# A change to a kernel

A Trainium2 kernel in Tile. Each change is traced through the code before it is run; then its result is given, and at the end why.

## The inputs

From the reference program:

~~~python
D_MODEL = 1024
BATCH = 1
SEQ = 512
DEPTH = 1
CHUNK = 64
D_MIX = D_MODEL
D_LRU = D_MIX // 2
D_SGU = D_MIX - D_LRU
LRU_HEADS = 8
LRU_HEAD_DIM = D_LRU // LRU_HEADS
CONV_WIDTH = 4
LRU_C = 8.0
SGU_HEADS = 8
SGU_HEAD_DIM = D_SGU // SGU_HEADS
SGU_BLOCK = 128
N_GROUPS = 4
EXPERTS_PER_GROUP = 8
N_EXPERTS = N_GROUPS * EXPERTS_PER_GROUP
TOP_K = 2
D_EXPERT = D_MODEL // 2
MOE_BLOCK = 512
EPS = 1e-6
kernel_name = "hybrid_rglru_gmlp_hmoe_block"
_drawn_inputs = setup_inputs
def setup_inputs(seed: int = 0) -> dict:
    key = jax.random.key(seed)
    ks = jax.random.split(key, 32)
    f32 = jnp.float32
    L = DEPTH
    nrm = lambda k, shape, scale: jax.random.normal(k, shape, f32) * scale
    gain = lambda k, shape: 1.0 + 0.01 * jax.random.normal(k, shape, f32)
    base = jax.random.uniform(ks[10], (L, D_LRU), f32, 0.9, 0.999) ** (1.0 / LRU_C)
    lru_lambda = jnp.log(base) - jnp.log1p(-base)
    return {
        "x": nrm(ks[0], (BATCH, SEQ, D_MODEL), 1.0),
        "c": nrm(ks[1], (BATCH, D_MODEL), 1.0),
        "ada_w": nrm(ks[2], (L, D_MODEL, 6 * D_MODEL), D_MODEL ** -0.5),
        "ada_b": nrm(ks[3], (L, 6 * D_MODEL), 0.01),
        "norm1_g": gain(ks[4], (L, D_MODEL)),
        "w_in": nrm(ks[5], (L, D_MODEL, 2 * D_MIX), D_MODEL ** -0.5),
        "conv_w": nrm(ks[6], (L, CONV_WIDTH, D_LRU), CONV_WIDTH ** -0.5),
        "conv_b": nrm(ks[7], (L, D_LRU), 0.01),
        "gate_a_w": nrm(ks[8], (L, LRU_HEADS, LRU_HEAD_DIM, LRU_HEAD_DIM), LRU_HEAD_DIM ** -0.5),
        "gate_a_b": nrm(ks[9], (L, D_LRU), 0.01),
        "gate_i_w": nrm(ks[11], (L, LRU_HEADS, LRU_HEAD_DIM, LRU_HEAD_DIM), LRU_HEAD_DIM ** -0.5),
        "gate_i_b": nrm(ks[12], (L, D_LRU), 0.01),
        "lru_lambda": lru_lambda,
        "sgu_ln_g": gain(ks[13], (L, D_SGU)),
        "sgu_ln_b": nrm(ks[14], (L, D_SGU), 0.01),
        "sgu_w": nrm(ks[15], (L, SGU_HEADS, SGU_BLOCK, SGU_BLOCK), SGU_BLOCK ** -0.5),
        "sgu_b": gain(ks[16], (L, SGU_HEADS, SGU_BLOCK)),
        "w_out": nrm(ks[17], (L, D_MIX, D_MODEL), D_MIX ** -0.5),
        "norm2_g": gain(ks[18], (L, D_MODEL)),
        "router_group_w": nrm(ks[19], (L, D_MODEL, N_GROUPS), D_MODEL ** -0.5),
        "router_group_b": nrm(ks[20], (L, N_GROUPS), 0.01),
        "router_expert_w": nrm(ks[21], (L, D_MODEL, N_EXPERTS), D_MODEL ** -0.5),
        "router_expert_b": nrm(ks[22], (L, N_EXPERTS), 0.01),
        "expert_w1": nrm(ks[23], (L, N_EXPERTS, D_MODEL, D_EXPERT), D_MODEL ** -0.5),
        "expert_w3": nrm(ks[24], (L, N_EXPERTS, D_MODEL, D_EXPERT), D_MODEL ** -0.5),
        "expert_w2": nrm(ks[25], (L, N_EXPERTS, D_EXPERT, D_MODEL), D_EXPERT ** -0.5),
        "final_g": gain(ks[26], (D_MODEL,)),
    }
def setup_inputs(seed=0):
    import zlib
    import numpy as np
    out = dict(_drawn_inputs(seed))
    spreads = {}
    factors = {'norm1_g': 12.86,
     'conv_b': 28.624,
     'gate_a_b': 64.0,
     'gate_i_b': 195.792,
     'sgu_ln_g': 200.0,
     'sgu_ln_b': 200.0,
     'sgu_b': 64.0,
     'norm2_g': 35.219,
     'router_group_b': 29.417,
     'router_expert_b': 118.173,
     'final_g': 164.374}
    for name, (base, spread) in spreads.items():
        noise = np.random.default_rng([zlib.crc32(name.encode()), seed]).standard_normal(out[name].shape)
        drawn = base * np.exp(spread * noise) if base else spread * noise
        out[name] = __import__('jax').numpy.asarray(drawn.astype(out[name].dtype))
    for name, factor in factors.items():
        out[name] = (out[name] * factor).astype(out[name].dtype)
    return out
~~~

## The kernel

This version passes the check below.

~~~python
import numpy as np
import concourse.bass as bass
import concourse.tile as tile
from concourse import mybir
from concourse._compat import with_exitstack
from contextlib import ExitStack
F32 = mybir.dt.float32
F32R = mybir.dt.float32r
BF = mybir.dt.bfloat16
I32 = mybir.dt.int32
AF = mybir.ActivationFunctionType
OP = mybir.AluOpType
AX = mybir.AxisListType
P = 128
S, D, KD = 512, 1024, 8
NT = S // P
E, F, FC = 32, 512, 4
SLOT = 64
NP = E // 2
OVER_AT = 5
NOVER = S * 2 // (SLOT + 1)
WP, WQ = 5, 2
EPS = 1e-6
@with_exitstack
def trunk(ctx, tc, a, out):
    nc = tc.nc
    sync, act, pool, dve, pe = nc.sync, nc.scalar, nc.gpsimd, nc.vector, nc.tensor
    ctx.enter_context(tc.manual_schedule(engines={mybir.EngineType.SP}))
    const = ctx.enter_context(tc.tile_pool(name="const", bufs=1))
    wp = ctx.enter_context(tc.tile_pool(name="wp", bufs=WP))
    small = ctx.enter_context(tc.tile_pool(name="small", bufs=2))
    psum = ctx.enter_context(tc.tile_pool(name="psum", bufs=2, space=bass.MemoryType.PSUM))
    ft = ctx.enter_context(tc.tile_pool(name="ft", bufs=2))
    front = ctx.enter_context(ExitStack())
    fp = front.enter_context(tc.tile_pool(name="fp", bufs=1))
    mixer = ctx.enter_context(ExitStack())
    fa = mixer.enter_context(tc.tile_pool(name="fa", bufs=1, side="right"))
    ring = ["h", "y", "c"]
    turn = [0]
    def bank(tag=None, shape=(P, 512), dt=F32):
        if tag is None:
            tag = ring[turn[0] % 3]
            turn[0] += 1
        return psum.tile(list(shape), dt, name=tag)
    def wtile(shape):
        return wp.tile(list(shape), F32, name="w8")
    def w8r():
        return ft.tile([P, 2, 2, 512], F32R, name="w8r", bufs=4)
    def t4(shape):
        return ft.tile(list(shape), F32, name="w8r", bufs=4)
    def t2(shape):
        return ft.tile(list(shape), F32, name="t2", bufs=6)
    def l8(dt=F32):
        return const.tile([P, 4, S], dt, name="l8", bufs=5)
    def split(hi, lo, src):
        act.activation(hi, src, AF.Copy)
        dve.tensor_tensor(lo, src, hi.bitcast(F32), op=OP.subtract)
    def three(o, w, x, first, last):
        pe.matmul(o, w[0], x[0], start=first, stop=False)
        pe.matmul(o, w[1], x[0], start=False, stop=False)
        pe.matmul(o, w[0], x[1], start=False, stop=last)
    def rep(v, n):
        return v.rearrange("p (a o) -> p a o", o=1).to_broadcast([P, v.shape[1], n])
    off = {}
    rows = []
    def load_rows(q, tile_, items):
        n = 0
        for name, ap in items:
            ap = ap.rearrange("(k p) -> k p", p=P)
            k = ap.shape[0]
            q.dma_start(tile_[n:n + k], ap)
            off[name] = n
            n += k
        return n
    rows_a = fa.tile([P, P], F32, name="rows_a")
    rows_b = fa.tile([P, P], F32, name="rows_b")
    pool.memset(rows_a, 0.0)
    pool.memset(rows_b, 0.0)
    load_rows(act, rows_a, (("c", a["c"][0]), ("g1n", a["norm1_g"][0]), ("g2n", a["norm2_g"][0]),
                            ("ada", a["ada_b"][0])))
    x2 = const.tile([P, NT, D], F32, name="x2")
    xv = a["x"][0].rearrange("(t p) d -> p t d", p=P)
    for t in range(NT):
        sync.dma_start(x2[:, t, :], xv[:, t, :])
    jp = fa.tile([P, P], F32, name="jp")
    pool.iota(jp, pattern=[[1, P]], base=0, channel_multiplier=-1, allow_small_or_imprecise_dtypes=True)
    ident = const.tile([P, P], F32, name="ident")
    dve.tensor_scalar(ident, jp, 0.0, None, op0=OP.is_equal)
    load_rows(pool, rows_b, (("gab", a["gate_a_b"][0]), ("gib", a["gate_i_b"][0]), ("cb", a["conv_b"][0]),
                             ("lam", a["lru_lambda"][0]), ("lng", a["sgu_ln_g"][0]), ("lnb", a["sgu_ln_b"][0]),
                             ("cw", a["conv_w"][0].rearrange("t f -> (t f)"))))
    class Ada:
        def __init__(self, pieces):
            self.pieces = pieces
        def load(self):
            n = len(self.pieces)
            step = (self.pieces[1] - self.pieces[0]) if n > 1 else 0
            w = a["ada_w"][0]
            self.w = []
            for kk in range(2):
                t = wtile((P, 4, 512))
                for q in range(n):
                    f = 512 // n
                    sync.dma_start(t[:, :, q * f:(q + 1) * f],
                                   w.rearrange("(k p) f -> p k f", p=P)[:, 4 * kk:4 * kk + 4,
                                                                       self.pieces[q]:self.pieces[q] + f])
                self.w.append(t)
        def mm(self):
            self.ps = bank("m")
            for k in range(KD):
                j = k % 4
                pe.matmul(self.ps[32 * j:32 * j + 32], crep[:, k, :], self.w[k // 4][:, j, :],
                          start=(k < 4), stop=(k >= 4), tile_position=(0, 32 * j))
            self.m = t2((P, 512))
            act.activation(self.m, self.ps, AF.Copy)
        def columns(self):
            ps = bank("m", (P, 4))
            for q in range(4):
                pe.matmul(ps[:, q:q + 1], self.m[:, q * P:(q + 1) * P], quad[:, 0:1], start=True, stop=True)
            return ps
        def row(self, t):
            ps = bank("m")
            pe.matmul(ps, quad, self.m, start=True, stop=True)
            dve.tensor_tensor(t, ps, t, op=OP.add)
    class Block:
        def __init__(self, src):
            self.src, self.raw, self.r = src, [], []
        def load(self, kk):
            raw = wtile((P, 4, 512))
            sync.dma_start(raw, self.src[:, 4 * kk:4 * kk + 4, :])
            self.raw.append(raw)
        def split(self, k):
            raw = self.raw[k // 4][:, k % 4]
            if k % 2 == 0:
                self.parts = w8r()
            hi, lo = self.parts[:, k % 2, 0], self.parts[:, k % 2, 1]
            split(hi, lo, raw)
            self.r.append((hi, lo))
    unit = [Ada((256 * q, 1024 + 256 * q)) for q in range(4)]
    unit += [Ada((2048,)), Ada((2560,))]
    unit += [Ada((3072 + 256 * q, 4096 + 256 * q)) for q in range(4)]
    unit += [Ada((5120,)), Ada((5632,))]
    w_in = a["w_in"][0].rearrange("(k p) f -> p k f", p=P)
    w_out = a["w_out"][0].rearrange("(k p) f -> p k f", p=P)
    b_xr, b_gr, b_u, b_v = [Block(w_in[:, :, 512 * i:512 * i + 512]) for i in range(4)]
    b_o = [Block(w_out[:, :, 512 * i:512 * i + 512]) for i in range(2)]
    unit[0].load()
    b_xr.load(0)
    for q in range(1, 4):
        unit[q].load()
    b_xr.load(1)
    def spread(t, ap):
        sync.dma_start(t, bass.AP(tensor=ap.tensor, offset=ap.offset, ap=[[0, P], [1, t.shape[1]]]))
    sbb = fa.tile([P, 4, P], F32, name="sbb")
    src = a["sgu_b"][0].rearrange("(c h) i -> h c i", h=2)
    for h in range(2):
        s = src[h]
        sync.dma_start(sbb[64 * h:64 * h + 64],
                       bass.AP(tensor=s.tensor, offset=s.offset, ap=[[0, 64]] + [list(q) for q in s.ap]))
    for kk in range(2):
        b_v.load(kk)
    gw = []
    for name in ("gate_a_w", "gate_i_w"):
        t = fa.tile([P, 4, P], F32, name=name)
        pool.memset(t, 0.0)
        src = a[name][0].rearrange("(c h) d e -> h d c e", h=2)
        for h in range(2):
            sync.dma_start(t[64 * h:64 * h + 64, :, 64 * h:64 * h + 64], src[h])
        gw.append(t)
    g1b = fp.tile([P, D], F32, name="g1b")
    spread(g1b, a["ada_b"][0, 2048:3072])
    unit[4].load()
    unit[5].load()
    for kk in range(2):
        b_gr.load(kk)
    unit[6].load()
    unit[7].load()
    for kk in range(2):
        b_u.load(kk)
    unit[8].load()
    unit[9].load()
    wr = fp.tile([P, KD, 36], F32, name="wr")
    sync.dma_start(wr[:, :, 0:4], a["router_group_w"][0].rearrange("(k p) g -> p k g", p=P))
    sync.dma_start(wr[:, :, 4:36], a["router_expert_w"][0].rearrange("(k p) g -> p k g", p=P))
    rb = fp.tile([P, 36], F32, name="rb")
    spread(rb[:, 0:4], a["router_group_b"][0])
    spread(rb[:, 4:36], a["router_expert_b"][0])
    g2b = const.tile([P, D], F32, name="g2b")
    spread(g2b, a["ada_b"][0, 5120:6144])
    for kk in range(2):
        b_o[0].load(kk)
    unit[10].load()
    unit[11].load()
    for kk in range(2):
        b_o[1].load(kk)
    identr = const.tile([P, P], F32R, name="identr")
    dve.tensor_copy(identr, ident)
    before = fp.tile([P, P], BF, name="before")
    dve.tensor_scalar(before, jp, 0.0, None, op0=OP.is_gt)
    ones = fp.tile([P, P], BF, name="ones")
    dve.memset(ones, 1.0)
    onesf = fa.tile([P, 64], F32, name="onesf")
    dve.memset(onesf, 1.0)
    pidx = fa.tile([P, P], F32, name="pidx")
    pool.iota(pidx, pattern=[[0, P]], base=0, channel_multiplier=1, allow_small_or_imprecise_dtypes=True)
    slot = const.tile([P, P], F32, name="slot")
    pool.iota(slot, pattern=[[1, P]], base=1, channel_multiplier=0, allow_small_or_imprecise_dtypes=True)
    desc = const.tile([P, E], F32, name="desc")
    pool.iota(desc, pattern=[[-1, E]], base=E, channel_multiplier=0, allow_small_or_imprecise_dtypes=True)
    half = const.tile([P, 4], F32, name="half")
    for c in range(4):
        dve.tensor_scalar(half[:, c:c + 1], pidx[:, :1], 64.0, None, op0=OP.is_ge if c % 2 else OP.is_lt)
    quad = fp.tile([P, P], F32, name="quad")
    dve.tensor_scalar(quad, pidx, 0.0, None, op0=OP.is_equal)
    for j in range(1, 4):
        dve.scalar_tensor_tensor(quad, pidx, 32.0 * j, quad, op0=OP.is_equal, op1=OP.add)
    def rstd_of(ms):
        n = ms.shape[1]
        v = small.tile([P, n], F32, name=f"rs_v{n}")
        r = small.tile([P, n], F32, name=f"rs_r{n}")
        t = small.tile([P, n], F32, name=f"rs_t{n}")
        dve.tensor_scalar(v, ms, EPS, None, op0=OP.add)
        act.activation(t, v, AF.Sqrt)
        dve.reciprocal(r, t)
        dve.tensor_tensor(t, r, r, op=OP.mult)
        dve.tensor_tensor(t, t, v, op=OP.mult)
        dve.tensor_scalar(t, t, -0.5, 1.5, op0=OP.mult, op1=OP.add)
        dve.tensor_tensor(r, r, t, op=OP.mult)
        return r
    cols_a = const.tile([P, P], F32, name="cols_a")
    cols_b = fa.tile([P, P], F32, name="cols_b")
    pt = bank(shape=(P, P))
    pe.transpose(pt, rows_a, ident)
    dve.tensor_copy(cols_a, pt)
    cond = fp.tile([P, KD], F32, name="cond")
    act.activation(cond, cols_a[:, 0:KD], AF.Silu)
    crep = fp.tile([P, KD, 32], F32, name="crep")
    dve.tensor_copy(crep, rep(cond, 32))
    def ca(name, k, n=1):
        return cols_a[:, off[name] + k:off[name] + k + n]
    def cb_(name, k):
        return cols_b[:, off[name] + k:off[name] + k + 1]
    ss = fp.tile([P, NT], F32, name="ss")
    xns = [t4((P, D)) for t in range(NT)]
    for t in range(NT):
        act.activation(xns[t], x2[:, t, :], AF.Square, scale=1.0 / 32.0, accum_out=ss[:, t:t + 1])
    sw = t4((P, 8, P))
    pool.dma_start(sw, a["sgu_w"][0].rearrange("h i j -> i h j"))
    r1 = rstd_of(ss)
    hl = const.tile([P, KD, S], F32R, name="b16l")
    hh = const.tile([P, KD, S], F32R, name="b16h")
    hT = [l8(), l8()]
    for t in range(NT):
        dve.tensor_scalar(xns[t], x2[:, t, :], r1[:, t:t + 1], None, op0=OP.mult)
        for kk in range(2):
            pt = bank(shape=(P, 4, P))
            for q in range(4):
                pe.transpose(pt[:, q, :], xns[t][:, (4 * kk + q) * P:(4 * kk + q + 1) * P], ident)
            act.activation(hT[kk][:, :, t * P:(t + 1) * P], pt, AF.Copy)
    s1 = const.tile([P, 2, KD], F32, name="s1")
    s2c = const.tile([P, 2, KD], F32, name="s2c")
    def modulate(u, q, s, gain, bias):
        ps = u.columns()
        t = small.tile([P, 2], F32, name="modt")
        dve.tensor_tensor(s[:, 1, 2 * q:2 * q + 2], ps[:, 0:2], ca("ada", bias + 2 * q, 2), op=OP.add)
        dve.scalar_tensor_tensor(t, ps[:, 2:4], 1.0, ca("ada", bias + 8 + 2 * q, 2), op0=OP.add, op1=OP.add)
        dve.tensor_tensor(s[:, 0, 2 * q:2 * q + 2], t, ca(gain, 2 * q, 2), op=OP.mult)
    def normed(k):
        h = hT[k // 4][:, k % 4, :]
        dve.tensor_scalar(h, h, s1[:, 0, k:k + 1], s1[:, 1, k:k + 1], op0=OP.mult, op1=OP.add)
        split(hh[:, k, :], hl[:, k, :], h)
    flat = [(b, k) for b in (b_xr, b_v, b_gr, b_u, b_o[0], b_o[1]) for k in range(KD)]
    done = [0]
    def split_to(n):
        while done[0] < min(n, len(flat)):
            b, k = flat[done[0]]
            b.split(k)
            done[0] += 1
    def proj_step(b, k, ps):
        w, x = b.r[k], (hh[:, k, :], hl[:, k, :])
        for c in range(4):
            sl = slice(c * P, (c + 1) * P)
            if b is b_v:
                three(ps[c], (x[0][:, sl], x[1][:, sl]), w, k == 0, k == KD - 1)
            else:
                three(ps[c], (w[0][:, sl], w[1][:, sl]), x, k == 0, k == KD - 1)
    def banks4():
        return [bank() for c in range(4)]
    ps = banks4()
    for q in range(4):
        unit[q].mm()
        modulate(unit[q], q, s1, "g1n", 0)
        normed(2 * q)
        normed(2 * q + 1)
        split_to(2 * q + 2)
        if q == 0:
            pt = bank("m", (P, P))
            pe.transpose(pt, rows_b, ident)
            dve.tensor_copy(cols_b, pt)
        else:
            proj_step(b_xr, 2 * q - 2, ps)
            proj_step(b_xr, 2 * q - 1, ps)
    proj_step(b_xr, 6, ps)
    split_to(10)
    proj_step(b_xr, 7, ps)
    split_to(12)
    xr = l8()
    for c in range(4):
        act.activation(xr[:, c, :], ps[c], AF.Copy)
    wT = fa.tile([P, 8, P], F32, name="wT")
    for hp in range(2):
        pt = bank("m", (P, 4, P))
        for q in range(4):
            pe.transpose(pt[:, q, :], sw[:, 4 * hp + q, :], ident)
        dve.tensor_copy(wT[:, 4 * hp:4 * hp + 4, :], pt)
    dve.memset(wT[64:P, :, 0:64], 0.0)
    lam = cols_b[:, off["lam"]:off["lam"] + 4]
    sp = fa.tile([P, 10, 4], F32, name="sp")
    dve.tensor_scalar(sp[:, 0], lam, -1.0, None, op0=OP.mult)
    dve.tensor_tensor(sp[:, 1], lam, sp[:, 0], op=OP.min)
    act.activation(sp[:, 2], sp[:, 1], AF.Exp)
    def softplus():
        dve.tensor_scalar(sp[:, 3], sp[:, 2], 2.0, None, op0=OP.add)
        dve.reciprocal(sp[:, 4], sp[:, 3])
        dve.tensor_tensor(sp[:, 3], sp[:, 2], sp[:, 4], op=OP.mult)
        dve.tensor_tensor(sp[:, 4], sp[:, 3], sp[:, 3], op=OP.mult)
        dve.memset(sp[:, 5], 1.0 / 17)
        for i in range(7, -1, -1):
            dve.tensor_tensor(sp[:, 5], sp[:, 5], sp[:, 4], op=OP.mult)
            dve.tensor_scalar(sp[:, 5], sp[:, 5], 1.0 / (2 * i + 1), None, op0=OP.add)
        dve.tensor_tensor(sp[:, 5], sp[:, 5], sp[:, 3], op=OP.mult)
        dve.tensor_scalar(sp[:, 6], sp[:, 0], 0.0, 8.0, op0=OP.max, op1=OP.mult)
        dve.scalar_tensor_tensor(sp[:, 7], sp[:, 5], 16.0, sp[:, 6], op0=OP.mult, op1=OP.add)
        dve.tensor_scalar(sp[:, 8], sp[:, 7], 0.5, None, op0=OP.mult)
        dve.tensor_scalar(sp[:, 9], sp[:, 7], -1.0, None, op0=OP.mult)
    hb = fa.tile([P, 8], F32, name="hb")
    dve.tensor_scalar(hb, cols_b[:, off["gab"]:off["gab"] + 8], 0.5, None, op0=OP.mult)
    xc = l8()
    def conv(c):
        dve.tensor_scalar(xc[:, c, :], xr[:, c, :], cb_("cw", 12 + c), cb_("cb", c), op0=OP.mult, op1=OP.add)
        for s in range(1, 4):
            dve.scalar_tensor_tensor(xc[:, c, s:], xr[:, c, :S - s], cb_("cw", 4 * (3 - s) + c), xc[:, c, s:],
                                     op0=OP.mult, op1=OP.add)
    pv = banks4()
    for k in range(KD):
        proj_step(b_v, k, pv)
        if k < 4:
            conv(k)
        if k == 3:
            unit[4].mm()
        if k % 2 == 1:
            split_to(13 + k)
        if k == 5:
            unit[4].row(g1b[:, 0:512])
        if k == 4:
            pt = bank("m", (P, 4, P))
            for c in range(4):
                for h in range(2):
                    pe.matmul(pt[64 * h:64 * h + 64, c, :], onesf, wT[:, 2 * c + h, :], start=True, stop=True,
                              tile_position=(0, 64 * h))
            for c in range(4):
                dve.scalar_tensor_tensor(sbb[:, c, :], pt[:, c, :], cb_("lnb", c), sbb[:, c, :], op0=OP.mult,
                                         op1=OP.add)
    split_to(20)
    softplus()
    vn = l8()
    for t in range(NT):
        act.activation(vn[:, t, :], pv[t], AF.Gelu_apprx_tanh)
    ra, ia = l8(), l8()
    for c in range(4):
        for i, t in enumerate((ra, ia)):
            ps = bank("m")
            pe.matmul(ps, gw[i][:, c, :], xc[:, c, :], start=True, stop=True)
            act.activation(t[:, c, :], ps, AF.Sigmoid, bias=cb_('gab' if i==0 else 'gib', c))
    mv = fa.tile([P, NT, 2], F32, name="mv")
    for t in range(NT):
        st = small.tile([P, 6], F32, name="bst")
        dve.bn_stats(st, vn[:, t, :])
        dve.bn_aggr(mv[:, t, :], st)
    t2s = [xr[:, c, :] for c in range(4)]
    for c in range(4):
        act.activation(t2s[c], ra[:, c, :], AF.Tanh, scale=sp[:, 8, c:c + 1])
    for c in range(4):
        act.activation(ra[:, c, :], ra[:, c, :], AF.Exp, scale=sp[:, 9, c:c + 1])
    def lru_a(c):
        q, al, xi = t2s[c], ra[:, c, :], ia[:, c, :]
        dve.scalar_tensor_tensor(q, al, 1.0, q, op0=OP.add, op1=OP.mult)
        pool.tensor_scalar(al, q, -1.0, 1.0, op0=OP.mult, op1=OP.add)
        dve.tensor_tensor(xi, xi, xc[:, c, :], op=OP.mult)
        dve.scalar_tensor_tensor(q, al, 1.0, q, op0=OP.add, op1=OP.mult)
        act.activation(q, q, AF.Sqrt)
    def lru_b(c):
        q, al, xi = t2s[c], ra[:, c, :], ia[:, c, :]
        dve.tensor_tensor(xi, xi, q, op=OP.mult)
        dve.tensor_tensor_scan(xi, al, xi, 0.0, op0=OP.mult, op1=OP.add)
    ps = banks4()
    for k in range(KD):
        proj_step(b_gr, k, ps)
        if k % 2 == 1:
            split_to(21 + k)
        if k == 3:
            unit[5].mm()
        if k == 4:
            unit[5].row(g1b[:, 512:1024])
        if k < 4:
            lru_a(k)
        if k == 5:
            unit[6].mm()
    split_to(28)
    rv = rstd_of(mv[:, :, 1])
    modulate(unit[6], 0, s2c, "g2n", 24)
    yy = [[l8(F32R), l8(F32R)]]
    gs = []
    for c in range(4):
        g = t2((P, S))
        act.activation(g, ps[c], AF.Gelu_apprx_tanh)
        gs.append(g)
    for c in range(4):
        lru_b(c)
    for c in range(4):
        dve.tensor_tensor(gs[c], gs[c], ia[:, c, :], op=OP.mult)
        split(yy[0][0][:, c, :], yy[0][1][:, c, :], gs[c])
    for t in range(NT):
        dve.tensor_scalar(vn[:, t, :], vn[:, t, :], mv[:, t, 0:1], rv[:, t:t + 1], op0=OP.subtract, op1=OP.mult)
    ps = banks4()
    for k in range(KD):
        proj_step(b_u, k, ps)
        if k % 2 == 1:
            split_to(29 + k)
        if k == 2:
            unit[7].mm()
        if k == 4:
            modulate(unit[7], 1, s2c, "g2n", 24)
    split_to(36)
    yy.append([l8(F32R), l8(F32R)])
    for c in range(4):
        g = t2((P, S))
        act.activation(g, ps[c], AF.Gelu_apprx_tanh)
        sT = bank("m", (P, NT, P))
        for t in range(NT):
            for h in range(2):
                hd = 2 * c + h
                pe.matmul(sT[64 * h:64 * h + 64, t, :], vn[:, t, hd * 64:hd * 64 + 64], wT[:, hd, :],
                          start=True, stop=True, tile_position=(0, 64 * h))
        sv = t2((P, NT, P))
        dve.scalar_tensor_tensor(sv, sT, cb_("lng", c),
                                 sbb[:, c, :].rearrange("p (o i) -> p o i", o=1).to_broadcast([P, NT, P]),
                                 op0=OP.mult, op1=OP.add)
        dve.tensor_tensor(g, g, sv.rearrange("p t i -> p (t i)"), op=OP.mult)
        split(yy[1][0][:, c, :], yy[1][1][:, c, :], g)
    mixer.close()
    wq = ctx.enter_context(tc.tile_pool(name="wq", bufs=WQ, side="right"))
    nh = const.tile([P, NT, D], F32R, name="b16h")
    nl = const.tile([P, NT, D], F32R, name="b16l")
    def out_step(hf, t, k, ps):
        y, sl = yy[k // 4], slice(t * P, (t + 1) * P)
        three(ps, (y[0][:, k % 4, sl], y[1][:, k % 4, sl]), b_o[hf].r[k], k == 0, k == KD - 1)
    def out_add(hf, t, ps):
        cs = slice(hf * 512, (hf + 1) * 512)
        mx = t2((P, 512))
        dve.tensor_tensor(mx, ps, g1b[:, cs], op=OP.mult)
        dve.tensor_tensor(x2[:, t, cs], x2[:, t, cs], mx, op=OP.add)
    ss2 = fp.tile([P, NT, 2], F32, name="ss2")
    xTs = [[None, None] for t in range(NT)]
    def turned(hf, t):
        cs = slice(hf * 512, (hf + 1) * 512)
        act.activation(nl[:, t, cs], x2[:, t, cs], AF.Square, scale=1.0 / 32.0, accum_out=ss2[:, t, hf:hf + 1])
        pt = bank("m", (P, 4, P))
        for q in range(4):
            k = 4 * hf + q
            pe.transpose(pt[:, q, :], x2[:, t, k * P:(k + 1) * P], ident)
        xTs[t][hf] = t2((P, 4, P))
        dve.tensor_copy(xTs[t][hf], pt)
    ps = banks4()
    for k in range(KD):
        for t in range(NT):
            out_step(0, t, k, ps[t])
        if k % 2 == 1:
            split_to(37 + k)
        if k in (0, 3):
            unit[8 + k // 3].mm()
        if k in (1, 4):
            modulate(unit[8 + k // 3], 2 + k // 3, s2c, "g2n", 24)
        if k == 5:
            unit[10].mm()
        if k == 6:
            unit[10].row(g2b[:, 0:512])
    split_to(44)
    for t in range(NT):
        out_add(0, t, ps[t])
    split_to(48)
    a2, sh2 = s2c[:, 0], s2c[:, 1]
    brep = [t2((P, 4, P)) for kk in range(2)]
    for kk in range(2):
        dve.tensor_copy(brep[kk], rep(sh2[:, 4 * kk:4 * kk + 4], P))
    def logit_bias():
        ps = bank("m", (P, 36))
        for k in range(KD):
            pe.matmul(ps, brep[k // 4][:, k % 4, :], wr[:, k, :], start=(k == 0), stop=(k == KD - 1))
        dve.tensor_tensor(rb, ps, rb, op=OP.add)
        for k in range(KD):
            pool.tensor_scalar(wr[:, k, :], wr[:, k, :], a2[:, k:k + 1], None, op0=OP.mult)
    lg = fp.tile([P, NT, 36], F32, name="lg")
    rs2 = [None] * NT
    chosen = fp.tile([P, NT, E], BF, name="chosen")
    ohs = fp.tile([P, NT, 2, E], F32, name="ohs")
    top = fp.tile([P, NT, 3], F32, name="top")
    rank = const.tile([P, NT, E], F32, name="rank")
    g4b = const.tile([P, 2, NT, 4 * SLOT], F32R, name="l8", bufs=5)
    def logits(t):
        ps = bank("m", (P, 36))
        for k in range(KD):
            pe.matmul(ps, xTs[t][k // 4][:, k % 4, :], wr[:, k, :], start=(k == 0), stop=(k == KD - 1))
        s2 = small.tile([P, 1], F32, name="s2")
        dve.tensor_tensor(s2, ss2[:, t, 0:1], ss2[:, t, 1:2], op=OP.add)
        r = rstd_of(s2)
        rs2[t] = r
        dve.scalar_tensor_tensor(lg[:, t, :], ps, r, rb, op0=OP.mult, op1=OP.add)
        act.activation(nh[:, t, :], x2[:, t, :], AF.Copy, scale=r)
    def first_max(o, m, v, n):
        mx = small.tile([P, 1], F32, name="fm_x")
        dve.tensor_reduce(m, v, axis=AX.X, op=OP.max)
        dve.scalar_tensor_tensor(o, v, m, desc[:, E - n:] if n < E else desc, op0=OP.is_ge, op1=OP.mult)
        dve.tensor_reduce(mx, o, axis=AX.X, op=OP.max)
        return mx
    def route(t):
        gl, el = lg[:, t, 0:4], lg[:, t, 4:36]
        go = small.tile([P, 4], F32, name="go")
        mx = first_max(go, top[:, t, 0:1], gl, 4)
        dve.tensor_scalar(go, go, mx, -1e30, op0=OP.is_lt, op1=OP.mult)
        e3 = el.rearrange("p (g e) -> p g e", g=4)
        dve.tensor_tensor(e3, e3, rep(go, 8), op=OP.add)
        oh = ohs[:, t]
        for i in range(2):
            mx = first_max(oh[:, i], top[:, t, 1 + i:2 + i], el, E)
            dve.tensor_scalar(oh[:, i], oh[:, i], mx, None, op0=OP.is_equal)
            if i == 0:
                dve.scalar_tensor_tensor(el, oh[:, 0], -1e38, el, op0=OP.mult, op1=OP.add)
        dve.tensor_tensor(chosen[:, t, :], oh[:, 0], oh[:, 1], op=OP.add)
    def ranks(t):
        ps = bank("m", (P, E))
        for tt in range(t):
            pe.matmul(ps, ones, chosen[:, tt, :], start=(tt == 0), stop=False)
        pe.matmul(ps, before, chosen[:, t, :], start=(t == 0), stop=True)
        dve.scalar_tensor_tensor(rank[:, t, :], ps, 1.0, chosen[:, t, :], op0=OP.add, op1=OP.mult)
        onehot(g4b[:, 0, t:t + 1, :], rank[:, t:t + 1, 0:4], 4, SLOT)
    def parts(t):
        dve.scalar_tensor_tensor(nl[:, t, :], x2[:, t, :], rs2[t], nh[:, t, :].bitcast(F32), op0=OP.mult,
                                 op1=OP.subtract)
    def onehot(g, rk, ne, ns):
        n = g.shape[1]
        dve.tensor_tensor(g.rearrange("p t (e i) -> p t e i", e=ne),
                          slot[:, :ns].rearrange("p (a b i) -> p a b i", a=1, b=1).to_broadcast([P, n, ne, ns]),
                          rk.rearrange("p t (e o) -> p t e o", o=1).to_broadcast([P, n, ne, ns]), op=OP.is_equal)
        return g
    for t in range(NT):
        ps = bank("h")
        for k in range(KD):
            out_step(1, t, k, ps)
            if k == 2 and t == 0:
                logit_bias()
            if k == 2 and t > 0:
                turned(1, t - 1)
            if k == 5 and t == 0:
                unit[11].mm()
            if k == 5 and t > 0:
                logits(t - 1)
                route(t - 1)
            if k == 1 and t > 1:
                ranks(t - 2)
                parts(t - 2)
        out_add(1, t, ps)
        turned(0, t)
    turned(1, NT - 1)
    ranks(NT - 2)
    parts(NT - 2)
    logits(NT - 1)
    unit[11].row(g2b[:, 512:1024])
    g4s = [g4b[:, q % 2] for q in range(E // 4)]
    xT4b = [const.tile([P, KD, 4 * SLOT], F32, name="l8", bufs=5) for q in range(2)]
    xT4s = [xT4b[q % 2] for q in range(E // 4)]
    acc = [bank(tag, (P, 2, 4 * SLOT)) for tag in ("c", "c", "y", "y")]
    def gather0(ts):
        for k in range(KD):
            for t in ts:
                for i, src in enumerate((nh, nl)):
                    pe.matmul(acc[k // 2][:, k % 2, :], src[:, t, k * P:(k + 1) * P], g4s[0][:, t, :],
                              start=(t == 0 and i == 0 and k % 2 == 0), stop=(t == NT - 1 and i == 1),
                              skip_group_check=True)
    gather0(range(NT - 1))
    route(NT - 1)
    ranks(NT - 1)
    parts(NT - 1)
    gather0((NT - 1,))
    def scale_shift(o, ps, k):
        if k % 2:
            dve.tensor_scalar(o, ps, a2[:, k:k + 1], sh2[:, k:k + 1], op0=OP.mult, op1=OP.add)
        else:
            act.activation(o, ps, AF.Identity, scale=a2[:, k:k + 1], bias=sh2[:, k:k + 1])
    for k in range(KD):
        scale_shift(xT4s[0][:, k, :], acc[k // 2][:, k % 2, :], k)
    gd = fp.tile([P, NT, 4], F32, name="gd")
    gsum = fp.tile([P, NT], F32, name="gsum")
    wt = fp.tile([P, 5, NT], F32, name="wt")
    dve.tensor_tensor(gd, lg[:, :, 0:4], top[:, :, 0:1].to_broadcast([P, NT, 4]), op=OP.subtract)
    act.activation(gd, gd, AF.Exp)
    dve.tensor_tensor(wt[:, 0], top[:, :, 2], top[:, :, 1], op=OP.subtract)
    act.activation(wt[:, 0], wt[:, 0], AF.Exp)
    dve.tensor_reduce(gsum, gd, axis=AX.X, op=OP.add)
    dve.tensor_scalar(wt[:, 1], wt[:, 0], 1.0, None, op0=OP.add)
    dve.tensor_tensor(wt[:, 1], wt[:, 1], gsum, op=OP.mult)
    dve.reciprocal(wt[:, 3], wt[:, 1])
    dve.tensor_tensor(wt[:, 4], wt[:, 3], wt[:, 0], op=OP.mult)
    for i in range(2):
        dve.tensor_tensor(ohs[:, :, i, :], ohs[:, :, i, :], rep(wt[:, 3 + i], E), op=OP.mult)
    dve.tensor_tensor(ohs[:, :, 0, :], ohs[:, :, 0, :], ohs[:, :, 1, :], op=OP.add)
    wtp = const.tile([P, NT, 2, E], F32R, name="wtp")
    act.activation(wtp[:, :, 0, :], ohs[:, :, 0, :], AF.Copy)
    dve.tensor_tensor(wtp[:, :, 1, :], ohs[:, :, 0, :], wtp[:, :, 0, :].bitcast(F32), op=OP.subtract)
    ps = bank("m", (P, E))
    for tt in range(NT):
        pe.matmul(ps, ones, chosen[:, tt, :], start=(tt == 0), stop=(tt == NT - 1))
    nb = t2((P, 3, E))
    count = nb[:, 2]
    dve.tensor_copy(count, ps)
    dve.tensor_scalar(nb[:, 0], count, SLOT + 0.5, None, op0=OP.is_ge)
    for j in range(1, (S - SLOT + P - 1) // P):
        dve.tensor_scalar(nb[:, 1], count, SLOT + j * P + 0.5, None, op0=OP.is_ge)
        dve.tensor_tensor(nb[:, 0], nb[:, 0], nb[:, 1], op=OP.add)
    dve.memset(nb[:, 1], 1.0)
    upto = const.tile([P, 2, E], F32, name="upto")
    dve.tensor_tensor_scan(upto[:, 1], nb[:, 1], nb[:, 0], 0.0, op0=OP.mult, op1=OP.add)
    dve.tensor_tensor(upto[:, 0], upto[:, 1], nb[:, 0], op=OP.subtract)
    n_over = const.tile([P, 1], I32, name="n_over")
    dve.tensor_copy(n_over, upto[:, 1, E - 1:E])
    over_le = t2((P, NOVER, E))
    dve.tensor_tensor(over_le, upto[:, 1:2, :].to_broadcast([P, NOVER, E]),
                      rep(slot[:, 0:NOVER], E), op=OP.is_lt)
    over_e = fp.tile([P, NOVER], F32, name="over_e")
    dve.tensor_reduce(over_e, over_le, axis=AX.X, op=OP.add)
    over_id = const.tile([P, NOVER], I32, name="over_id")
    dve.tensor_scalar(over_id, over_e, E - 1.0, None, op0=OP.min)
    def gather_units(g, xT, ks):
        n = g.shape[2]
        hold = {}
        def unit(k, part):
            if part == 0:
                if k % 2 == 0 or "ps" not in hold:
                    hold["ps"] = bank("m", (P, 2, n))
                hold[k] = hold["ps"][:, k % 2, :]
            for t in (0, 1) if part == 0 else (2, 3):
                for i, src in enumerate((nh, nl)):
                    pe.matmul(hold[k], src[:, t, k * P:(k + 1) * P], g[:, t, :],
                              start=(t == 0 and i == 0), stop=(t == NT - 1 and i == 1))
            if part == 1:
                scale_shift(xT[:, k, :], hold[k], k)
        return [(lambda k=k, part=part: unit(k, part)) for k in ks for part in range(2)]
    ex = None
    def combine_units(cT, yh, yl):
        def unit(t, hf):
            cs = slice(hf * 512, (hf + 1) * 512)
            ps = bank("c")
            pe.matmul(ps, cT[:, t, :], yh[:, cs], start=True, stop=False)
            pe.matmul(ps, cT[:, t, :], yl[:, cs], start=False, stop=True)
            dve.tensor_tensor(x2[:, t, cs], x2[:, t, cs], ps, op=OP.add)
        return [(lambda t=t, hf=hf: unit(t, hf)) for hf in range(2) for t in range(NT)]
    def transposed_onehot(g, cT):
        pt = bank("m", (P, NT, P), F32R)
        for t in range(NT):
            pe.transpose(pt[:, t, :], g[:, t, :], identr)
        act.activation(cT, pt.bitcast(F32), AF.Copy)
    def hidden_t(gt):
        pt = bank("m", (P, FC, P))
        for q in range(FC):
            pe.transpose(pt[:, q, :], gt[:, q * P:(q + 1) * P], ident)
        gT = ex.tile([P, FC, P], F32, name="gT")
        act.activation(gT, pt, AF.Copy)
        return gT
    def expert_out(mm, yh, yl):
        for hf in range(2):
            y = bank("y")
            cs = slice(hf * 512, (hf + 1) * 512)
            mm(y, cs)
            yf = t2((P, 512))
            dve.tensor_tensor(yf, y, g2b[:, cs], op=OP.mult)
            split(yh[:, cs], yl[:, cs], yf)
    yb = [const.tile([P, 2, D], F32R, name="l8", bufs=5) for i in range(2)]
    nout = [0]
    def parts_out():
        nout[0] += 1
        return yb[0][:, nout[0] % 2], yb[1][:, nout[0] % 2]
    front.close()
    ex = ctx.enter_context(tc.tile_pool(name="ex", bufs=2))
    nload = [0]
    def weights(srcs, n, f):
        r = [[] for _ in srcs]
        for kk in range(srcs[0].shape[0] // (n * P)):
            for i, src in enumerate(srcs):
                turn = nload[0] % (WP + WQ + 4)
                if turn < WP:
                    t = wtile((P, n, f))
                elif turn < WP + WQ:
                    t = wq.tile([P, n, f], F32, name="w8q")
                else:
                    t = t4((P, n, f))
                nload[0] += 1
                sync.dma_start(t, src.rearrange("(k p) f -> p k f", p=P)[:, n * kk:n * kk + n, :])
                r[i] += [t[:, q, :] for q in range(n)]
        return r
    def pair(pr, before_y, after):
        es = (2 * pr, 2 * pr + 1)
        w1 = weights([a["expert_w1"][0, e] for e in es], 4, F)
        w3 = weights([a["expert_w3"][0, e] for e in es], 4, F)
        w2 = weights([a["expert_w2"][0, e] for e in es], 2, D)
        sl = slice((pr % 2) * 2 * SLOT, (pr % 2 + 1) * 2 * SLOT)
        g, xT = g4s[pr // 2][:, :, sl], xT4s[pr // 2][:, :, sl]
        def up(w):
            h = bank("h")
            for k in range(KD):
                for j in range(2):
                    pe.matmul(h[64 * j:64 * j + 64], xT[:, k, 64 * j:64 * j + 64], w[j][k],
                              start=(k == 0), stop=(k == KD - 1), tile_position=(0, 64 * j))
            return h
        h1 = up(w1)
        s = t2((P, F))
        act.activation(s, h1, AF.Silu)
        ps = bank("m", (P, 2, 2))
        for t in range(NT):
            pe.matmul(ps, g[:, t, :], wtp[:, t, :, 2 * pr:2 * pr + 2], start=(t == 0), stop=(t == NT - 1))
        ws = small.tile([P, 5], F32, name="ws")
        dve.scalar_tensor_tensor(ws[:, 0:4], ps.rearrange("p a b -> p (a b)"), 1.0, half, op0=OP.mult, op1=OP.mult,
                                 accum_out=ws[:, 4:5])
        cT = ex.tile([P, NT, P], F32R, name="cT")
        transposed_onehot(g, cT)
        h3 = up(w3)
        gt = t2((P, F))
        dve.scalar_tensor_tensor(gt, s, ws[:, 4:5], h3, op0=OP.mult, op1=OP.mult)
        for u in before_y:
            u()
        gT = hidden_t(gt)
        for u in after:
            u()
        yh, yl = parts_out()
        def mm(y, cs):
            for q in range(FC):
                for j in range(2):
                    pe.matmul(y[64 * j:64 * j + 64], gT[:, q, 64 * j:64 * j + 64], w2[j][q][:, cs],
                              start=(q == 0), stop=(q == FC - 1), tile_position=(0, 64 * j))
        expert_out(mm, yh, yl)
        return combine_units(cT, yh, yl)
    spare = [x.rearrange("p (h k) s -> p h (k s)", h=2) for x in xT4b]
    over_i = const.tile([P, 1], F32, name="over_i")
    def over_block(number, i):
        me = small.tile([P, 2, E], F32, name="me")
        v = small.tile([P, 8], F32, name="ov")
        dve.tensor_scalar(me[:, 0], upto[:, 0], over_i, None, op0=OP.is_le)
        dve.scalar_tensor_tensor(me[:, 0], upto[:, 1], over_i, me[:, 0], op0=OP.is_gt, op1=OP.mult)
        e = nc.values_load(over_id[0:1, number], engines=[mybir.EngineType.SP], min_val=0, max_val=E - 1)
        w1, w3, w2 = [weights([a[name][0, bass.ds(e, 1)].rearrange("e d f -> (e d) f")], n, f)[0]
                      for name, n, f in (("expert_w1", 4, F), ("expert_w3", 4, F), ("expert_w2", 2, D))]
        dve.scalar_tensor_tensor(me[:, 1], upto[:, 0], 1.0, me[:, 0], op0=OP.mult, op1=OP.mult,
                                 accum_out=v[:, 1:2])
        dve.tensor_tensor(v[:, 2:3], over_i, v[:, 1:2], op=OP.subtract)
        dve.tensor_scalar(v[:, 2:3], v[:, 2:3], float(P), float(SLOT), op0=OP.mult, op1=OP.add)
        dve.tensor_scalar(over_i, over_i, 1.0, None, op0=OP.add)
        for t in range(NT):
            dve.scalar_tensor_tensor(me[:, 1], rank[:, t, :], 1.0, me[:, 0], op0=OP.mult, op1=OP.mult,
                                     accum_out=v[:, 4 + t:5 + t])
        dve.tensor_scalar(v[:, 4:8], v[:, 4:8], v[:, 2:3], None, op0=OP.subtract)
        g = g4b[:, i, :, 0:P]
        onehot(g, rep(v[:, 4:8], 1), 1, P)
        ps = bank("m", (P, 2, E))
        for t in range(NT):
            pe.matmul(ps, g[:, t, :], wtp[:, t, :, :], start=(t == 0), stop=(t == NT - 1))
        ws = small.tile([P, 2, E], F32, name="wso")
        wc = small.tile([P, 1], F32, name="wco")
        dve.scalar_tensor_tensor(ws, ps, 1.0,
                                 me[:, 0].rearrange("p (o e) -> p o e", o=1).to_broadcast([P, 2, E]),
                                 op0=OP.mult, op1=OP.mult, accum_out=wc)
        cT = ex.tile([P, NT, P], F32R, name="cT")
        transposed_onehot(g, cT)
        xe = spare[i][:, 0]
        for hf in range(2):
            cs = slice(hf * 512, (hf + 1) * 512)
            ps = bank("c")
            for t in range(NT):
                pe.matmul(ps, g[:, t, :], nh[:, t, cs], start=(t == 0), stop=False)
                pe.matmul(ps, g[:, t, :], nl[:, t, cs], start=False, stop=(t == NT - 1))
            act.activation(xe[:, cs], ps, AF.Copy)
        xT = spare[i][:, 1].rearrange("p (k s) -> p k s", k=KD)
        for k in range(KD):
            pt = bank("m", (P, P))
            pe.transpose(pt, xe[:, k * P:(k + 1) * P], ident)
            scale_shift(xT[:, k, :], pt, k)
        hs = []
        for w in (w1, w3):
            h = bank("h")
            for k in range(KD):
                pe.matmul(h, xT[:, k, :], w[k], start=(k == 0), stop=(k == KD - 1))
            hs.append(h)
        s = t2((P, F))
        act.activation(s, hs[0], AF.Silu)
        gt = t2((P, F))
        dve.scalar_tensor_tensor(gt, s, wc, hs[1], op0=OP.mult, op1=OP.mult)
        gT = hidden_t(gt)
        yh, yl = parts_out()
        def mm(y, cs):
            for q in range(FC):
                pe.matmul(y, gT[:, q, :], w2[q][:, cs], start=(q == 0), stop=(q == FC - 1))
        expert_out(mm, yh, yl)
        for u in combine_units(cT, yh, yl):
            u()
    comb = []
    for pr in range(NP):
        q = pr // 2
        if q + 1 < E // 4:
            if pr % 2 == 0:
                onehot(g4s[q + 1], rank[:, :, 4 * q + 4:4 * q + 8], 4, SLOT)
            gath = gather_units(g4s[q + 1], xT4s[q + 1], range(4 * (pr % 2), 4 * (pr % 2) + 4))
        else:
            gath = []
        fill = []
        for i in range(8):
            fill += comb[i:i + 1] + gath[i:i + 1]
        comb = pair(pr, fill[:6], fill[6:])
        if pr == OVER_AT:
            for u in comb:
                u()
            comb = []
            n = nc.values_load(n_over[0:1, :], min_val=0, max_val=NOVER)
            dve.memset(over_i, 0.0)
            with tc.If(n > 0):
                over_block(slice(0, 1), (pr // 2) % 2)
    for u in comb:
        u()
    dve.memset(over_i, 1.0)
    nload[0] = 0
    with tc.For_i(1, n, 1) as i:
        over_block(bass.ds(i, 1), 0)
    fg = spare[1][:, 0]
    ap = a["final_g"]
    act.dma_start(fg, bass.AP(tensor=ap.tensor, offset=ap.offset, ap=[[0, P], [1, D]]))
    fin = [spare[0][:, 0], spare[0][:, 1], spare[1][:, 1]]
    o = out[0].rearrange("(t p) d -> p t d", p=P)
    for t in range(NT):
        y = fin[t % 3]
        s2 = small.tile([P, 1], F32, name="s2")
        act.activation(y, x2[:, t, :], AF.Square, scale=1.0 / 32.0, accum_out=s2)
        r = rstd_of(s2)
        dve.scalar_tensor_tensor(y, x2[:, t, :], r, fg, op0=OP.mult, op1=OP.mult)
        sync.dma_start(o[:, t, :], y)
_INS = ["x", "c", "ada_w", "ada_b", "norm1_g", "w_in", "conv_w", "conv_b", "gate_a_w", "gate_a_b", "gate_i_w",
        "gate_i_b", "lru_lambda", "sgu_ln_g", "sgu_ln_b", "sgu_w", "sgu_b", "w_out", "norm2_g", "router_group_w",
        "router_group_b", "router_expert_w", "router_expert_b", "expert_w1", "expert_w3", "expert_w2", "final_g"]
def kernel(**inputs):
    import concourse.bacc as bacc
    from concourse.bass_utils import run_bass_kernel_spmd
    nc = bacc.Bacc("TRN2", target_bir_lowering=False, num_devices=1)
    arrays, aps = {}, {}
    for name in _INS:
        v = np.ascontiguousarray(inputs[name])
        arrays[f"in_{name}"] = v
        aps[name] = nc.dram_tensor(f"in_{name}", v.shape, mybir.dt.from_np(v.dtype), kind="ExternalInput").ap()
    out = nc.dram_tensor("out_0", (1, S, D), F32, kind="ExternalOutput").ap()
    with tile.TileContext(nc) as tc:
        trunk(tc, aps, out)
    r = run_bass_kernel_spmd(nc, [arrays], core_ids=[0])
    return r.results[0]["out_0"]
~~~

## The check

Each version is built for the chip and then run in the instruction-level simulator with its race detector on. The run must end, and the outputs must be finite and agree with the reference within bounds. A version can fail by a data race, a semaphore race, a deadlock, NaN or inf, wrong values, a read of memory that it has not written, or a refusal by the build. The simulator fills memory that was never written with NaN and refuses most reads of bytes that still belong to an earlier tile. Tile gives a tile its slot at its first write; tiles of one tag take their slots in the order in which the code first writes them, while other ready work may be reordered; a deadlock over slots is found when the kernel is built.

## Change 1, to the kernel above

~~~diff
--- before.py
+++ after.py
@@ -20,6 +20,7 @@
 OVER_AT = 5
 NOVER = S * 2 // (SLOT + 1)
 WP, WQ = 5, 2
+WARM = 8
 EPS = 1e-6
 @with_exitstack
 def trunk(ctx, tc, a, out):
@@ -76,8 +77,9 @@
     rows_b = fa.tile([P, P], F32, name="rows_b")
     pool.memset(rows_a, 0.0)
     pool.memset(rows_b, 0.0)
-    load_rows(act, rows_a, (("c", a["c"][0]), ("g1n", a["norm1_g"][0]), ("g2n", a["norm2_g"][0]),
-                            ("ada", a["ada_b"][0])))
+    rows_c = fa.tile([KD, P], F32, name="rows_c")
+    act.dma_start(rows_c, a["c"][0].rearrange("(k p) -> k p", p=P))
+    load_rows(act, rows_a, (("g1n", a["norm1_g"][0]), ("g2n", a["norm2_g"][0]), ("ada", a["ada_b"][0])))
     x2 = const.tile([P, NT, D], F32, name="x2")
     xv = a["x"][0].rearrange("(t p) d -> p t d", p=P)
     for t in range(NT):
@@ -145,10 +147,14 @@
     b_xr, b_gr, b_u, b_v = [Block(w_in[:, :, 512 * i:512 * i + 512]) for i in range(4)]
     b_o = [Block(w_out[:, :, 512 * i:512 * i + 512]) for i in range(2)]
     unit[0].load()
+    unit[1].load()
     b_xr.load(0)
-    for q in range(1, 4):
-        unit[q].load()
+    unit[2].load()
+    unit[3].load()
     b_xr.load(1)
+    sw = [t2((P, 4, P)) for i in range(2)]
+    for i in range(2):
+        sync.dma_start(sw[i], a["sgu_w"][0].rearrange("h i j -> i h j")[:, 4 * i:4 * i + 4, :])
     def spread(t, ap):
         sync.dma_start(t, bass.AP(tensor=ap.tensor, offset=ap.offset, ap=[[0, P], [1, t.shape[1]]]))
     sbb = fa.tile([P, 4, P], F32, name="sbb")
@@ -227,36 +233,39 @@
         dve.tensor_scalar(t, t, -0.5, 1.5, op0=OP.mult, op1=OP.add)
         dve.tensor_tensor(r, r, t, op=OP.mult)
         return r
+    cond = fa.tile([P, KD], F32, name="cond")
+    act.activation(cond, ident[:, 0:KD], AF.Silu)
+    pt = bank("m", (P, P))
+    for i in range(WARM):
+        pe.matmul(pt, ident, ident, start=True, stop=True)
+    pt = bank("m", (P, KD))
+    pe.transpose(pt, rows_c, ident[0:KD, 0:KD])
+    act.activation(cond, pt, AF.Silu)
+    crep = fp.tile([P, KD, 32], F32, name="crep")
+    dve.tensor_copy(crep, rep(cond, 32))
     cols_a = const.tile([P, P], F32, name="cols_a")
     cols_b = fa.tile([P, P], F32, name="cols_b")
-    pt = bank(shape=(P, P))
-    pe.transpose(pt, rows_a, ident)
-    dve.tensor_copy(cols_a, pt)
-    cond = fp.tile([P, KD], F32, name="cond")
-    act.activation(cond, cols_a[:, 0:KD], AF.Silu)
-    crep = fp.tile([P, KD, 32], F32, name="crep")
-    dve.tensor_copy(crep, rep(cond, 32))
     def ca(name, k, n=1):
         return cols_a[:, off[name] + k:off[name] + k + n]
     def cb_(name, k):
         return cols_b[:, off[name] + k:off[name] + k + 1]
     ss = fp.tile([P, NT], F32, name="ss")
+    hl = const.tile([P, KD, S], F32R, name="b16l")
+    hh = const.tile([P, KD, S], F32R, name="b16h")
+    hT = [l8(), l8()]
     xns = [t4((P, D)) for t in range(NT)]
     for t in range(NT):
         act.activation(xns[t], x2[:, t, :], AF.Square, scale=1.0 / 32.0, accum_out=ss[:, t:t + 1])
-    sw = t4((P, 8, P))
-    pool.dma_start(sw, a["sgu_w"][0].rearrange("h i j -> i h j"))
-    r1 = rstd_of(ss)
-    hl = const.tile([P, KD, S], F32R, name="b16l")
-    hh = const.tile([P, KD, S], F32R, name="b16h")
-    hT = [l8(), l8()]
     for t in range(NT):
-        dve.tensor_scalar(xns[t], x2[:, t, :], r1[:, t:t + 1], None, op0=OP.mult)
+        dve.tensor_scalar(xns[t], x2[:, t, :], rstd_of(ss[:, t:t + 1]), None, op0=OP.mult)
         for kk in range(2):
             pt = bank(shape=(P, 4, P))
             for q in range(4):
                 pe.transpose(pt[:, q, :], xns[t][:, (4 * kk + q) * P:(4 * kk + q + 1) * P], ident)
             act.activation(hT[kk][:, :, t * P:(t + 1) * P], pt, AF.Copy)
+    pt = bank("m", (P, P))
+    pe.transpose(pt, rows_a, ident)
+    dve.tensor_copy(cols_a, pt)
     s1 = const.tile([P, 2, KD], F32, name="s1")
     s2c = const.tile([P, 2, KD], F32, name="s2c")
     def modulate(u, q, s, gain, bias):
@@ -286,24 +295,21 @@
                 three(ps[c], (w[0][:, sl], w[1][:, sl]), x, k == 0, k == KD - 1)
     def banks4():
         return [bank() for c in range(4)]
-    ps = banks4()
     for q in range(4):
         unit[q].mm()
         modulate(unit[q], q, s1, "g1n", 0)
         normed(2 * q)
         normed(2 * q + 1)
         split_to(2 * q + 2)
-        if q == 0:
+    ps = banks4()
+    for k in range(KD):
+        proj_step(b_xr, k, ps)
+        if k == 5:
             pt = bank("m", (P, P))
             pe.transpose(pt, rows_b, ident)
             dve.tensor_copy(cols_b, pt)
-        else:
-            proj_step(b_xr, 2 * q - 2, ps)
-            proj_step(b_xr, 2 * q - 1, ps)
-    proj_step(b_xr, 6, ps)
-    split_to(10)
-    proj_step(b_xr, 7, ps)
-    split_to(12)
+        if k >= 6:
+            split_to(2 * k - 2)
     xr = l8()
     for c in range(4):
         act.activation(xr[:, c, :], ps[c], AF.Copy)
@@ -311,7 +317,7 @@
     for hp in range(2):
         pt = bank("m", (P, 4, P))
         for q in range(4):
-            pe.transpose(pt[:, q, :], sw[:, 4 * hp + q, :], ident)
+            pe.transpose(pt[:, q, :], sw[hp][:, q, :], ident)
         dve.tensor_copy(wT[:, 4 * hp:4 * hp + 4, :], pt)
     dve.memset(wT[64:P, :, 0:64], 0.0)
     lam = cols_b[:, off["lam"]:off["lam"] + 4]
~~~

### Trace

1. The hunks, in order.
- H1: adds `WARM = 8`.
- H2: `c` leaves `rows_a` for a new tile `rows_c` [8,128] in `fa`; `off` becomes g1n 0, g2n 8, ada 16.
- H3: load order becomes unit0, unit1, b_xr(0), unit2, unit3, b_xr(1) on tag `w8` (5 slots); `sw` becomes two tiles of tag `t2` (6 slots), loaded on `sync`.
- H4: `cond` moves to `fa`, with a dummy Silu; eight matmuls go into an "m" tile; `rows_c` is transposed into "m"; `rstd_of` runs per t (tags `rs_v1`, `rs_r1`, `rs_t1`); the `cols_a` transpose moves after the `hT` loop; the old `sw` (tag `w8r`) goes.
- H5: all unit mm, normed and split steps come before `banks4()` and the `b_xr` projection; the `cols_b` transpose moves to k == 5; `split_to(10)` and `split_to(12)` run at k = 6, 7.
- H6: `sw[hp][:, q, :]` replaces `sw[:, 4*hp+q, :]`.

2. H2. Is every `ca` read still right? `rows_a` rows 0..63 are loaded and the rest were set by `pool.memset(rows_a, 0.0)`. The largest read is `ca("ada", bias + 8 + 2*q, 2)` with bias 24 and q 3: column 16+38 = 54, and 55. That is below 64. All readers go through `off`. `rows_c` is fully written by its DMA, 8 rows of 128.

3. H4, `cond`. The dummy `act.activation(cond, ident[:, 0:KD], AF.Silu)` reads `ident`, which `dve.tensor_scalar(ident, jp, ...)` wrote earlier. The second activation overwrites all of `cond`. `pe.transpose(pt, rows_c, ident[0:KD, 0:KD])` has in [8,128], identity [8,8] and out [128,8] in fp32 PSUM, with both operands at partition 0. So `pt[p,k] = c[128k+p]`, equal to the old `cols_a[:, 0:KD]`. ScalarE may read PSUM. `crep` reads `cond` long before `mixer.close()`.

4. H4, warm-up. Each matmul has `start=True, stop=True` and overwrites the same [128,128] region; nothing reads it. The tile's last accessor is the eighth matmul, so its slot frees. The `rows_c` tile is a separate "m" tile. The `cols_a` tile is the third "m" tile and needs one of these two slots; both free without depending on anything later.

5. H4, per-t `rstd_of`. The tags have 2 slots. `r` of t=0 is read by `dve.tensor_scalar(xns[0], ...)` before t=2 writes its `r`, and likewise `r` of t=1 before t=3. `cols_a` is written before the first `modulate`. The ring `turn` shifts by one, but `banks4()` still takes four tiles over three tags of two slots. These points are closed.

6. H3, tag `w8`, 5 slots. First-write order on SP: u0a, u0b, u1a, u1b, xr0 fill the five slots. u2a and u2b wait for u0a and u0b, which are freed by `unit[0].mm()`. u3a and u3b wait for `unit[1].mm()`. xr1 then needs one of xr0, u2a, u2b, u3a, u3b to free, and `unit[2].mm()` does that if it can run. After it come the `sw` DMAs, `sbb`, then `b_v.load`.

7. H3, tag `t2`, a new ordering tie. `self.m = t2((P, 512))` in `mm` has tag `t2`. In code order `sw[0]` and `sw[1]` are written before every `self.m`, and tiles of one tag are first written in code order. So `act.activation(self.m, self.ps, AF.Copy)` of unit 0 comes after the first writes of `sw[0]` and `sw[1]`. Those DMAs sit on `sync` after `b_xr.load(1)`, under `tc.manual_schedule(engines={mybir.EngineType.SP})`. Its name and the hand-ordered loads indicate that SP keeps code order. The question: can xr1 get a slot before unit 0's `m` is written?

8. Run it by hand with `m0` blocked.
- `unit[0].mm()` matmuls write "m" tile ps0 and read only `crep` and u0a, u0b. They finish, and u0a, u0b free. u2a, u2b load. ps0 holds one "m" slot until the Copy into `m0`.
- The next "m" tile in code order is `ps = bank("m", (P, 4))` in `columns()` of unit 0. Its first write is `pe.matmul(ps[:, q:q+1], self.m[...], quad[:, 0:1], ...)`, which reads `m0`, so it is blocked.
- `self.ps` of unit 1 is the following "m" tile. It is first written after the `columns` tile, so `unit[1].mm()` cannot start. `unit[2].mm()` comes later still.
- The slots of `w8` now hold u1a, u1b, xr0, u2a, u2b.

9. Can xr0 free a slot? It is read by `b_xr.split(0..3)`, whose `parts` use tag `w8r`, 4 slots, shared with `xns`. Those free after the transposes of step 5, which need no `m`. The splits write `hi` on ACT and `lo` on DVE from `raw` alone. If they are moved ahead, xr0 frees and u3a loads. Then u3b needs a slot among u1a, u1b, u2a, u2b, u3a, and all of these are freed only by unit 1, 2 or 3 matmuls. The cycle: u3b waits on `unit[1].mm()`; that waits on the `columns` tile of unit 0; that waits on `m0`; `m0` waits on the first write of `sw[1]`; that waits behind u3b and xr1 on SP. No reordering of ready work breaks it. In the passing kernel `sw` had tag `w8r` and was loaded by `pool`, and `m0` was the first `t2` tile, so this edge did not exist.

10. Remaining `t2` count, for completeness. `sw[0]` and `sw[1]` plus m0..m3 are six tiles in six slots, and each `m` frees after `columns()`. Capacity alone would suffice; the order is what binds.

11. H5, tag `w8r`. `split_to(8)` makes four `parts` tiles (k 0-1, 2-3, 4-5, 6-7), filling all four slots once the `xns` are free. `split_to(10)` at k=6 and `split_to(12)` at k=7 take slots freed by `proj_step` for k ≤ 3. Later `split_to(14)` in the `b_v` loop finds the xr parts for k 4-5 free. `cols_b` is written at k=5, before its first reader `lam`. The projection keeps `start` at k==0 and `stop` at k==7, each chunk in its own bank, and the "m" transpose goes to a different bank.

12. H6. `sw[hp][:, q, :]` holds head 4*hp+q, the same data as before. On space, `rows_c` adds 512 B per partition and `cond` 32 B in `fa`, while `fp` loses `cond`. That growth is small, and the allocator's total is not formed here.

13. Weighing. The data, shapes and operands of H2, H4, H5 and H6 close. The fault is the cycle of step 9 over `t2` order, "m" order and the five `w8` slots. It holds on every schedule as long as SP issues in code order. A deadlock over slots is found at build, before any value is computed. A refusal for space is possible but unlikely at this growth. The forecast is a deadlock.

Verdict before the run: it deadlocks (chance of passing: 14 in 100).

### Result

The version deadlocked.

~~~text
DeadlockException: Deadlock detected!
Tile w8_126 (needed by I-127, InstDMACopy from kernel.py::106) is waiting for a slot of tag 'w8' (without tag= or offset=, a tile's tag is its name) of pool 'wp' (bufs=5); all of that tag's slots are held by w8_109, w8_112, w8_117, w8_120, w8_123.
If the tiles on a line above must be live at the same time, raise bufs= for their tag or give some of them another tag.
  line 871, in kernel: with tile.TileContext(nc) as tc:
~~~

## Trying a fix

Step 9 found this fault. The message's waiting w8_126 is u3b, and w8_109, w8_112, w8_117, w8_120 and w8_123 are u1a, u1b, u2a, u2b and u3a. A repair must let both first writes of sw precede every SP load that waits for a w8 slot.

~~~diff
--- before.py
+++ after.py
@@ -150,10 +150,10 @@
     unit[1].load()
     b_xr.load(0)
+    sw = [t2((P, 4, P)) for i in range(2)]
+    for i in range(2):
+        sync.dma_start(sw[i], a["sgu_w"][0].rearrange("h i j -> i h j")[:, 4 * i:4 * i + 4, :])
     unit[2].load()
     unit[3].load()
     b_xr.load(1)
-    sw = [t2((P, 4, P)) for i in range(2)]
-    for i in range(2):
-        sync.dma_start(sw[i], a["sgu_w"][0].rearrange("h i j -> i h j")[:, 4 * i:4 * i + 4, :])
     def spread(t, ap):
         sync.dma_start(t, bass.AP(tensor=ap.tensor, offset=ap.offset, ap=[[0, P], [1, t.shape[1]]]))
~~~

The first five w8 tiles load without a wait, and the two sw loads follow into free t2 slots. The m tiles of units 0 to 3 then take the other four, so unit 1 can run and free slots for u3b and xr1. No byte is added: fa stays below the 16 KiB that wq later needs on that side. The remaining risk is a second wait in the reordered front or in the shifted bank ring; traced by hand, neither closes a cycle. Chance of passing: 88 in 100.

The patched version passed the check.

The run confirms that nothing else in the change fails the check; the patched version was not run on a chip. The patch cures the fault and keeps both tiles on `sync` under `t2`. It gives up the place of the `sw` loads behind `b_xr.load(1)`.

"A repair must let both first writes of sw precede every SP load that waits" is too strong. Preceding u3b is enough, and `pool.dma_start` would also cut the edge.

## Why change 1 failed

The rule that decides is the one stated for the check: tiles of one tag are first written in code order. A load placed on a hand-ordered queue behind waiting DMAs therefore holds back every later first write of its tag, even with slots free.

In the passing kernel `sw` had tag `w8r` and was loaded by `pool`, and unit 0's `self.m` was the first `t2` tile.

On a chip. The build stops while the instructions are being ordered, so no program exists and nothing reaches a chip.

The trace in hindsight. Step 9 decided it, built on the `t2` order tie of step 7 and the "m" order of step 8. One sentence of step 6 is false: u3a did not wait for `unit[1].mm()`, since it holds a slot, the one xr0 freed, while u1a and u1b are still held; of the two, u3b alone waits. Step 7 rested on an inference: it inferred from `tc.manual_schedule(engines={mybir.EngineType.SP})` that SP keeps code order, and the deadlock bears that out. Step 9's open branch, whether the xr0 splits move ahead, is settled as yes: xr0 is not among the holders. The patched version keeps `rows_c`, the warm-up matmuls, the per-t `rstd_of` and the moved `split_to` calls, so the closures in steps 2 to 5 and 11, and step 12's view that the added space fits, hold in the check.

To carry over. When a change gives an early-loaded tile a tag shared with later intermediates, list that tag's first writes in code order. Then check that the load does not stand on a hand-ordered queue behind DMAs whose slots are freed only through those intermediates; counting slots alone does not show this cycle.
